# Row size of the conditioning weight ring (`two_rows`): half rows in the first feed-forward block's last early group, whole rows afterwards

A Trainium2 kernel in Tile, reviewed for correctness before it was run.

## The reference

~~~python
import jax, jax.numpy as jnp
from jax import lax
import numpy as np
D_MODEL = 2048
BATCH = 1
SEQ = 256
DEPTH = 1
RET_HEADS = 8
RET_QK_DIM = 128
RET_V_DIM = 256
RET_CHUNK = 128
RET_ROPE_BASE = 10000.0
SWA_Q_HEADS = 32
SWA_KV_HEADS = 8
SWA_HEAD_DIM = 64
SWA_WINDOW = 128
SWA_BLOCK = 128
D_FF = 5632
NORM_EPS = 1e-6
NEG_INF = -1e30
RET_QK_W = RET_HEADS * RET_QK_DIM
RET_V_W = RET_HEADS * RET_V_DIM
SWA_Q_W = SWA_Q_HEADS * SWA_HEAD_DIM
SWA_KV_W = SWA_KV_HEADS * SWA_HEAD_DIM
IN_SIZES = [RET_QK_W, RET_QK_W, RET_V_W, RET_V_W, SWA_Q_W, SWA_KV_W, SWA_KV_W, D_MODEL, D_MODEL]
IN_WIDTH = sum(IN_SIZES)
IN_SPLITS = [int(v) for v in np.cumsum(IN_SIZES)[:-1]]
N_MOD = 9
kernel_name = 'hybrid_retention_swa_macaron_adaln'
def rms_norm(x, gain):
    xf = x.astype(jnp.float32)
    y = xf * lax.rsqrt(jnp.mean(xf * xf, axis=-1, keepdims=True) + NORM_EPS)
    return (y * gain.astype(jnp.float32)).astype(x.dtype)
def modulate(h, shift, scale):
    return h * (1.0 + scale[:, None, :]) + shift[:, None, :]
def swiglu(h, w_gu, w_down):
    gate, up = jnp.split(h @ w_gu, 2, axis=-1)
    return (jax.nn.silu(gate) * up) @ w_down
def rotary(t, pos):
    half = t.shape[-1] // 2
    inv_freq = 1.0 / (RET_ROPE_BASE ** (jnp.arange(half, dtype=jnp.float32) / half))
    ang = pos[:, None] * inv_freq[None, :]
    cos = jnp.cos(ang)[None, :, None, :]
    sin = jnp.sin(ang)[None, :, None, :]
    t1, t2 = t[..., :half], t[..., half:]
    return jnp.concatenate([t1 * cos - t2 * sin, t2 * cos + t1 * sin], axis=-1)
def retention_chunkwise(q, k, v):
    b, s, h, dk = q.shape
    dv = v.shape[-1]
    C = RET_CHUNK
    n = s // C
    log_gamma = jnp.log(1.0 - 2.0 ** (-5.0 - jnp.arange(h, dtype=jnp.float32)))
    idx = jnp.arange(C, dtype=jnp.float32)
    diff = idx[:, None] - idx[None, :]
    intra_decay = jnp.where(diff[None] >= 0,
                            jnp.exp(log_gamma[:, None, None] * jnp.maximum(diff, 0.0)[None]), 0.0)
    k = k * (dk ** -0.5)
    qc = q.reshape(b, n, C, h, dk)
    kc = k.reshape(b, n, C, h, dk)
    vc = v.reshape(b, n, C, h, dv)
    scores = jnp.einsum('bnqhd,bnkhd->bnhqk', qc, kc) * intra_decay[None, None]
    intra = jnp.einsum('bnhqk,bnkhe->bnqhe', scores, vc)
    k_decay = jnp.exp(log_gamma[None, :] * (C - 1.0 - idx[:, None]))
    chunk_kv = jnp.einsum('bnkhd,kh,bnkhe->nbhde', kc, k_decay, vc)
    chunk_decay = jnp.exp(log_gamma * C)[None, :, None, None]
    def step(state, kv):
        return chunk_decay * state + kv, state
    _, prev = lax.scan(step, jnp.zeros((b, h, dk, dv), jnp.float32), chunk_kv)
    q_decay = jnp.exp(log_gamma[None, :] * (idx[:, None] + 1.0))
    cross = jnp.einsum('bnqhd,nbhde->bnqhe', qc, prev) * q_decay[None, None, :, :, None]
    return (intra + cross).reshape(b, s, h, dv)
def swa_with_sinks(q, k, v, sinks):
    b, s, hq, d = q.shape
    hkv = k.shape[2]
    g = hq // hkv
    L = SWA_BLOCK
    n = s // L
    qb = q.reshape(b, n, L, hkv, g, d)
    def band(t):
        tp = jnp.pad(t, ((0, 0), (L, 0), (0, 0), (0, 0)))
        prev = tp[:, :s].reshape(b, n, L, hkv, d)
        cur = t.reshape(b, n, L, hkv, d)
        return jnp.concatenate([prev, cur], axis=2)
    kb, vb = band(k), band(v)
    logits = jnp.einsum('bnqhgd,bnkhd->bnhgqk', qb, kb).astype(jnp.float32) * (d ** -0.5)
    iq = jnp.arange(L)[:, None]
    ik = jnp.arange(2 * L)[None, :]
    rel = iq + L - ik
    blk = jnp.arange(n)[:, None, None]
    valid = (rel >= 0)[None] & (rel < SWA_WINDOW)[None] & (blk * L - L + ik[None] >= 0)
    logits = jnp.where(valid[None, :, None, None], logits, NEG_INF)
    sink = jnp.broadcast_to(sinks.reshape(hkv, g).astype(jnp.float32)[None, None, :, :, None, None],
                            logits.shape[:-1] + (1,))
    probs = jax.nn.softmax(jnp.concatenate([logits, sink], axis=-1), axis=-1)[..., :-1]
    out = jnp.einsum('bnhgqk,bnkhd->bnqhgd', probs.astype(v.dtype), vb)
    return out.reshape(b, s, hq * d)
def token_mixing(h, w_in, w_ret_branch, w_swa_branch, w_out, sinks):
    b, s, _ = h.shape
    rq, rk, rv, rg, sq, sk, sv, gl_ret, gl_swa = jnp.split(h @ w_in, IN_SPLITS, axis=-1)
    pos = jnp.arange(s, dtype=jnp.float32)
    rq = rotary(rq.reshape(b, s, RET_HEADS, RET_QK_DIM).astype(jnp.float32), pos)
    rk = rotary(rk.reshape(b, s, RET_HEADS, RET_QK_DIM).astype(jnp.float32), pos)
    rv = rv.reshape(b, s, RET_HEADS, RET_V_DIM).astype(jnp.float32)
    ro = retention_chunkwise(rq, rk, rv)
    ro = ro * lax.rsqrt(jnp.mean(ro * ro, axis=-1, keepdims=True) + NORM_EPS)
    ro = (jax.nn.silu(rg.astype(jnp.float32)) * ro.reshape(b, s, RET_V_W)).astype(h.dtype)
    y_ret = ro @ w_ret_branch
    so = swa_with_sinks(sq.reshape(b, s, SWA_Q_HEADS, SWA_HEAD_DIM),
                        sk.reshape(b, s, SWA_KV_HEADS, SWA_HEAD_DIM),
                        sv.reshape(b, s, SWA_KV_HEADS, SWA_HEAD_DIM), sinks)
    y_swa = so @ w_swa_branch
    merged = jax.nn.sigmoid(gl_ret) * y_ret + jax.nn.sigmoid(gl_swa) * y_swa
    return merged @ w_out
def setup_inputs(seed: int = 0) -> dict:
    key = jax.random.key(seed)
    ks = jax.random.split(key, 18)
    f32 = jnp.float32
    D = D_MODEL
    def nrm(k, shape, scale):
        return jax.random.normal(k, shape, f32) * scale
    return {
        'x': nrm(ks[0], (BATCH, SEQ, D), 1.0),
        'c': nrm(ks[1], (BATCH, D), 1.0),
        'w_ada': nrm(ks[2], (DEPTH, D, N_MOD * D), 0.5 * D ** -0.5),
        'b_ada': nrm(ks[3], (DEPTH, N_MOD * D), 0.01),
        'norm_ffn1': 1.0 + nrm(ks[4], (DEPTH, D), 0.02),
        'w_ffn1_gu': nrm(ks[5], (DEPTH, D, 2 * D_FF), D ** -0.5),
        'w_ffn1_down': nrm(ks[6], (DEPTH, D_FF, D), D_FF ** -0.5),
        'norm_mix': 1.0 + nrm(ks[7], (DEPTH, D), 0.02),
        'w_in': nrm(ks[8], (DEPTH, D, IN_WIDTH), D ** -0.5),
        'w_ret_branch': nrm(ks[9], (DEPTH, RET_V_W, D), RET_V_W ** -0.5),
        'w_swa_branch': nrm(ks[10], (DEPTH, SWA_Q_W, D), SWA_Q_W ** -0.5),
        'w_out': nrm(ks[11], (DEPTH, D, D), D ** -0.5),
        'sinks': nrm(ks[12], (DEPTH, SWA_Q_HEADS), 1.0),
        'norm_ffn2': 1.0 + nrm(ks[13], (DEPTH, D), 0.02),
        'w_ffn2_gu': nrm(ks[14], (DEPTH, D, 2 * D_FF), D ** -0.5),
        'w_ffn2_down': nrm(ks[15], (DEPTH, D_FF, D), D_FF ** -0.5),
        'norm_final': 1.0 + nrm(ks[16], (D,), 0.02),
    }
def reference(x, c, w_ada, b_ada, norm_ffn1, w_ffn1_gu, w_ffn1_down, norm_mix, w_in,
              w_ret_branch, w_swa_branch, w_out, sinks, norm_ffn2, w_ffn2_gu, w_ffn2_down,
              norm_final):
    b = x.shape[0]
    c_act = jax.nn.silu(c)
    for l in range(DEPTH):
        mod = (c_act @ w_ada[l] + b_ada[l]).reshape(b, N_MOD, D_MODEL)
        h = modulate(rms_norm(x, norm_ffn1[l]), mod[:, 0], mod[:, 1])
        x = x + 0.5 * mod[:, 2][:, None, :] * swiglu(h, w_ffn1_gu[l], w_ffn1_down[l])
        h = modulate(rms_norm(x, norm_mix[l]), mod[:, 3], mod[:, 4])
        x = x + mod[:, 5][:, None, :] * token_mixing(h, w_in[l], w_ret_branch[l], w_swa_branch[l],
                                                      w_out[l], sinks[l])
        h = modulate(rms_norm(x, norm_ffn2[l]), mod[:, 6], mod[:, 7])
        x = x + 0.5 * mod[:, 8][:, None, :] * swiglu(h, w_ffn2_gu[l], w_ffn2_down[l])
    return rms_norm(x, norm_final)
_drawn_inputs = setup_inputs
def setup_inputs(seed=0):
    import zlib
    import numpy as np
    out = dict(_drawn_inputs(seed))
    spreads = {}
    factors = {'b_ada': 6.85,
     'norm_ffn1': 8.0,
     'norm_mix': 8.0,
     'sinks': 64.0,
     'norm_ffn2': 21.86,
     'norm_final': 8.57}
    for name, (base, spread) in spreads.items():
        noise = np.random.default_rng([zlib.crc32(name.encode()), seed]).standard_normal(out[name].shape)
        drawn = base * np.exp(spread * noise) if base else spread * noise
        out[name] = __import__('jax').numpy.asarray(drawn.astype(out[name].dtype))
    for name, factor in factors.items():
        out[name] = (out[name] * factor).astype(out[name].dtype)
    return out
~~~

## The kernel before

This version passed the check below.

Parts that the change does not touch are left out, as marked.

~~~python
from contextlib import ExitStack, nullcontext
import numpy as np
import concourse.bass as bass
import concourse.tile as tile
from concourse import mybir
from concourse._compat import with_exitstack
F32 = mybir.dt.float32
F32R = mybir.dt.float32r
U16 = mybir.dt.uint16
AF = mybir.ActivationFunctionType
ALU = mybir.AluOpType
AX = mybir.AxisListType
PSUM = bass.MemoryType.PSUM
P = 128
S = 256
D = 2048
DFF = 5632
NT = S // P
KD = D // P
KF = DFF // P
CH = 512
KB = 4
EPS = 1e-6
RAWS = 4
EARLY = 8
RH, RDK, RDV = 8, 128, 256
QH, KVH, HD = 32, 8, 64
O_RQ, O_RK, O_RV, O_RG = 0, 1024, 2048, 4096
O_SQ, O_SK, O_SV, O_GR, O_GS = 6144, 8192, 8704, 9216, 11264
C_ID = 0
C_COS = C_ID + P
C_SIN = C_COS + NT * 64
C_MASK = C_SIN + NT * 64
C_DEC = C_MASK + 3 * P
C_END = C_DEC + RH * 2 * P
# ... lines 36 to 90 left out
):
# ... lines 92 to 94 left out
    one = ctx.enter_context(tc.tile_pool(name="one", bufs=1))
    raws = ctx.enter_context(tc.tile_pool(name="raws", bufs=RAWS))
    wsp = ctx.enter_context(tc.tile_pool(name="wsp", bufs=3))
    asp = ctx.enter_context(tc.tile_pool(name="asp", bufs=2))
    slots = ctx.enter_context(tc.tile_pool(name="slots", bufs=4))
    tmp = ctx.enter_context(tc.tile_pool(name="tmp", bufs=5))
    flat = ctx.enter_context(tc.tile_pool(name="flat", bufs=3))
    back = ctx.enter_context(tc.tile_pool(name="back", bufs=4))
    two = ctx.enter_context(tc.tile_pool(name="two", bufs=2))
    psa = ctx.enter_context(tc.tile_pool(name="psa", bufs=4, space=PSUM))
    psm = ctx.enter_context(tc.tile_pool(name="psm", bufs=2, space=PSUM))
    psd = ctx.enter_context(tc.tile_pool(name="psd", bufs=2, space=PSUM))
    HALF = -0.5
    uid = [0]
    def nm(s):
        uid[0] += 1
        return f"{s}_{uid[0]}"
    def acc_bank():
        return psa.tile([P, CH], F32, tag="acc", name=nm("pa"))
    def bank():
        return psm.tile([P, CH], F32, tag="ps", name=nm("ps"))
    def side_bank():
        return psd.tile([P, CH], F32, tag="pd", name=nm("pd"))
    def t512():
        return tmp.tile([P, CH], F32, tag="t512", name=nm("t"))
    def a512():
        return t512()
    def slot():
        return slots.tile([P, KD * S], F32, tag="slot", name=nm("slot"))
    def small(n, tag):
        return two.tile([P, n], F32, tag=tag, name=nm(tag))
    small_c = one.tile([P, C_DEC], F32, tag="small_c", name="small_c")
    ident = small_c[:, C_ID : C_ID + P]
    c_row = one.tile([P, D], F32, tag="row", name="c_row")[0:1, :]
    nc.sync.dma_start(c_row, c)
    b_rows = b_ada.rearrange("(k p) -> k p", p=P)
    rows = t512()
    def small_loads():
        nc.scalar.dma_start(ident, consts[:, C_ID : C_ID + P])
        nc.scalar.dma_start(rows[:, P : 2 * P], b_rows[:P])
        nc.scalar.dma_start(rows[:KD, :P], norm_ffn1[0].rearrange("(k p) -> k p", p=P))
        for i, src in enumerate((norm_mix, norm_ffn2)):
            nc.gpsimd.dma_start(
                rows[i * KD : (i + 1) * KD, 3 * P :], src[0].rearrange("(k p) -> k p", p=P)
            )
        nc.gpsimd.dma_start(rows[: 9 * KD - P, 2 * P : 3 * P], b_rows[P:])
    x_sb = one.tile([P, NT, D], F32, tag="x", name="x_sb")
    eps = one.tile([P, 1], F32, tag="eps", name="eps")
    nc.vector.memset(eps, EPS)
    ones = t512()[0:1, :P]
    nc.vector.memset(ones, 1.0)
    sink_b = one.tile([P, QH], F32, tag="sink", name="sink_b")
    cact = one.tile([P, D], F32, tag="cact", name="cact")
    def spread(j):
        pt = acc_bank()
        nc.tensor.matmul(pt, ones, c_row[:, j * CH : (j + 1) * CH], start=True, stop=True)
        nc.scalar.activation(cact[:, j * CH : (j + 1) * CH], pt, AF.Silu)
    gains = one.tile([P, 3, KD], F32, tag="gains", name="gains")
    bcols = one.tile([P, 9, KD], F32, tag="bcols", name="bcols")
    all_b = bcols.rearrange("p m k -> p (m k)")
    def columns_first():
        pt = bank()
        nc.tensor.transpose(pt[:, :KD], rows[:KD, :P], ident[:KD, :KD])
        nc.tensor.transpose(pt[:, P : 2 * P], rows[:, P : 2 * P], ident)
        nc.scalar.mul(gains[:, 0, :], pt[:, :KD], HALF)
        nc.scalar.copy(all_b[:, :P], pt[:, P : 2 * P])
    def columns_rest():
        pt = bank()
        n, at = 2 * KD, 9 * KD - P
        with tc.issue_after(newest[-1]):
            nc.tensor.transpose(pt[:, :n], rows[:n, 3 * P :], ident[:n, :n])
            nc.tensor.transpose(
                pt[:, P : P + at], rows[:at, 2 * P : 3 * P], ident[:at, :at]
            )
        nc.vector.tensor_copy(gains[:, 1:, :].rearrange("p g k -> p (g k)"), pt[:, :n])
        nc.vector.tensor_copy(all_b[:, P:], pt[:, P : P + at])
        for m in (4, 7):
            nc.vector.tensor_scalar_add(bcols[:, m, :], bcols[:, m, :], 1.0)
    modc = one.tile([P, 9, KD], F32, tag="modc", name="modc")
    AQ = 4
    def ada_load(m, k, w, loads=1):
        src = w_ada[(m * KD + k) * P : (m * KD + k + 1) * P, :]
        for i in range(loads):
            at = slice(i * D // loads, (i + 1) * D // loads)
            nc.sync.dma_start(w[:, at], src[:, at])
    def ada_pass(k, w, sums, q, passes=AQ, first=0):
        n = D // passes
        at = slice(q * n, (q + 1) * n)
        here = w[:, (q - first) * n : (q + 1 - first) * n]
        nc.vector.tensor_tensor_reduce(
            out=here,
            in0=here,
            in1=cact[:, at],
            scale=1.0,
            scalar=0.0,
            op0=ALU.mult,
            op1=ALU.add,
            accum_out=sums[:, k, q : q + 1],
        )
    def ada_sums():
        return two.tile([P, KD, AQ], F32, tag="sums", name=nm("sums"))
    def ada_end(m, ks, sums, i=None, passes=AQ):
        dest = modc[:, m, ks]
        if passes > 1:
            nc.vector.tensor_reduce(
                out=dest, in_=sums[:, ks, :passes], axis=AX.X, op=ALU.add
            )
            nc.vector.tensor_add(dest, dest, bcols[:, m, ks])
        else:
            nc.vector.tensor_add(dest, sums[:, ks, 0], bcols[:, m, ks])
        if i is not None:
            nc.vector.tensor_mul(dest, dest, gains[:, i, ks])
    def raw_row():
        raw = raws.tile([P, KB, CH], F32, tag="raw", name=nm("raw"))
        return raw.rearrange("p k n -> p (k n)")
    def two_rows(both=None):
        both = slot() if both is None else both
        turn = [both[:, i * D // 2 : (i + 1) * D // 2] for i in range(4)]
        def place():
            turn.append(turn.pop(0))
            return turn[-1]
        return place
    own_sums = [
        small_c[:, C_COS : C_COS + KD * AQ].rearrange("p (k q) -> p k q", q=AQ)
    ]
    def conditioning(outputs, place, behind):
        tiles = [(m, k) for m, _, _ in outputs for k in range(KD)]
        held = {}
        step = asked = 0
        def ask(at):
            (m, k), q = tiles[at // AQ], at % AQ
            w = place()
            n = min(w.shape[1] * AQ // D, AQ - q)
            w = w[:, : n * D // AQ]
            c0 = q * D // AQ
            nc.sync.dma_start(
                w, w_ada[(m * KD + k) * P : (m * KD + k + 1) * P, c0 : c0 + n * D // AQ]
            )
            for i in range(n):
                held[at + i] = (w, q)
            return n
        for m, gain, row in outputs:
            sums = own_sums.pop() if own_sums else ada_sums()
            for k in range(KD):
                for q in range(AQ):
                    while asked <= step + pace["ahead"] and asked < AQ * len(tiles):
                        asked += ask(asked)
                    w, first = held.pop(step)
                    if behind is not None and step < 2 * AQ:
                        with tc.issue_after(behind.ins):
                            ada_pass(k, w, sums, q, first=first)
                    else:
                        ada_pass(k, w, sums, q, first=first)
                    step += 1
                    if k == KD - 1 and q == AQ - 1:
                        ada_end(m, slice(0, KD), sums, gain)
                        if row is not None:
                            gate_out(m, row)
                    yield
    def gate_out(m, row):
        ps = bank()
        nc.tensor.transpose(ps[:KD, :P], modc[:, m, :], ident)
        flat = t512()[:KD, :P]
        nc.scalar.mul(flat, ps[:KD, :P], row)
        nc.gpsimd.dma_start(gate_d[m // 3].rearrange("(k p) -> k p", p=P), flat)
    def gate_row():
        return one.tile([P, D], F32, tag="row", name=nm("row"))
    gate_d = [tc.dram_tile([D], F32, name=f"gate_d{i}") for i in range(3)]
    def gate_load(row, m):
        return nc.gpsimd.dma_start(row, gate_d[m // 3][None, :].broadcast_to([P, D]))
    pace = {"steps": iter(()), "rate": 0.0, "due": 0.0, "behind": None}
    def set_pace(outputs, halves, place, ahead):
        assert next(pace["steps"], None) is None
        pace["steps"] = conditioning(outputs, place, pace["behind"])
        pace["rate"] = len(outputs) * KD * AQ / halves
        pace["due"] = 0.0
        pace["ahead"] = ahead
    def tick():
        pace["due"] += pace["rate"]
        while pace["due"] >= 1.0:
            pace["due"] -= 1.0
            next(pace["steps"], None)
    turns = []
    def turn_step():
        for one_turn in list(turns):
            if next(one_turn, turns) is turns:
                turns.remove(one_turn)
    def soon(one_turn):
        next(one_turn)
        turns.append(one_turn)
    side = []
    def step():
        while side:
            try:
                next(side[0])
                break
            except StopIteration:
                side.pop(0)
    def load(w, kb, c0):
        raw = raws.tile([P, KB, CH], F32, tag="raw", name=nm("raw"))
        nc.sync.dma_start(raw, w[c0 // CH, :, kb * KB : (kb + 1) * KB, :])
        return raw
    def products(banks, ah, al, wh, wl, starts, ends, halves=range(NT), seeded=False):
        n = ah.shape[1]
        parts = ((ah, wh), (al, wh), (ah, wl))
        for i, (act, weights) in enumerate(parts):
            for j in range(n):
                for t in halves:
                    product = nc.tensor.matmul(
                        banks[t],
                        act[:, j, t * P : (t + 1) * P],
                        weights[:, j, :],
                        start=starts and i == 0 and j == 0,
                        stop=ends and i == 2 and j == n - 1,
                        skip_group_check=seeded,
                    )
        newest.append(product.ins)
        del newest[:-1]
    def split(pool, tag, src, n, hi_engine="act"):
        k = src.shape[1]
        hi = pool.tile([P, 2, n], F32R, tag=tag + "h", name=nm(tag + "h"))[:, :k, :]
        lo = pool.tile([P, 2, n], F32R, tag=tag + "l", name=nm(tag + "l"))[:, :k, :]
        cast.append(nc.scalar.copy(hi, src).ins)
        del cast[:-1]
        low.append(nc.vector.tensor_sub(lo, src, hi.bitcast(F32)).ins)
        del low[:-1]
        return hi, lo
    cast, low, newest = [], [], []
    def pair_tile():
        return asp.tile([P, 2, CH], F32, tag="a", name=nm("a"))
    class Held:
        def __init__(self):
            self.hi = one.tile([P, KD, S], F32R, tag="hh", name=nm("hh"))
            self.lo = one.tile([P, KD, S], F32R, tag="hl", name=nm("hl"))
        def pair(self, k2):
            return self.hi[:, 2 * k2 : 2 * k2 + 2, :], self.lo[:, 2 * k2 : 2 * k2 + 2, :]
    class Whole:
        def __init__(self, tiles):
            self.tiles = tiles
        def pair(self, k2, home=None):
# ... lines 335 to 337 left out
            if home is None:
                both = pair_tile()
                home = [both[:, i].bitcast(F32R) for i in range(2)]
            hi, lo = (one_half.rearrange("p (k s) -> p k s", k=2) for one_half in home)
            nc.scalar.copy(hi, v)
            nc.vector.tensor_sub(lo, v, hi.bitcast(F32))
            return hi, lo
    class Kept(Whole):
# ... lines 346 to 349 left out
        def pair(self, k2, home=None):
            if k2 < 4:
                return super().pair(k2, home)
            if k2 not in self.made:
                both = self.home[:, k2 - 4, :].rearrange("p (i n) -> p i n", i=2)
                self.made[k2] = super().pair(k2, [both[:, i] for i in range(2)])
            return self.made[k2]
    def gemm_part(act, w, col0s, banks, kb, KT, ahead=None, close=None):
# ... lines 358 to 376 left out
    def home_tile():
        return slots.tile([P, 2, KD * P], F32R, tag="slot", name=nm("home"))
# ... lines 379 to 382 left out
    def at_first_use(make):
        made = []
        def get():
            if not made:
                made.append(make())
            return made[0]
        return get
# ... lines 390 to 400 left out
    def weight_by_parts(w, kb, c0, home=None):
        raw = load(w, kb, c0)
        made = {}
        def high(h):
            if home is None:
                made[h] = [
                    wsp.tile([P, 2, CH], F32R, tag=tag, name=nm(tag)) for tag in ("wh", "wl")
# ... lines 408 to 425 left out
    def turn_by_dma(dest, src, pool=flat, tag="flat"):
        held = {}
        def apart():
            planes = pool.tile([P, CH], F32, tag=tag, name=nm("flat"))
# ... lines 430 to 434 left out
        def turn():
            turned = back.tile([P, 2, KB, P], U16, tag="back", name=nm("back"))
# ... lines 437 to 442 left out
        def together():
            with tc.issue_after(cast[-1]):
                for i in range(2):
                    nc.scalar.copy(into[:, :, :, i], held["turned"][:, i])
        return apart, turn, together
    def rsqrt(v, n):
        r = small(n, f"rs{n}")
# ... lines 450 to 459 left out
    def flat_tile():
        return flat.tile([P, CH], F32, tag="flat", name=nm("flat"))
# ... lines 462 to 529 left out
    def later_by_pairs(work):
# ... lines 531 to 534 left out
        for a in range(0, len(work), 2):
            for which in (1, 2):
                yield
                for parts in work[a : a + 2]:
                    parts[which]()
    def later_by_three(work):
        (a0, t0, m0), (a1, t1, m1), (a2, t2, m2), (a3, t3, m3) = work
# ... lines 542 to 549 left out
    def later_at_once(work):
        for which, steps in enumerate((4, 1, 0)):
            for parts in work:
                parts[which]()
            for _ in range(steps):
                yield
    def swiglu_up(banks_g, banks_u, tiles, ci, parts=None, by_dma=False, behind=None):
        k0 = ci * KB
        dest = tiles[k0 // KD].rearrange("p (k s) -> p k s", s=S)
        kk = k0 % KD
        work = []
        for t in range(NT):
            s = t512()
            g, u = banks_g[t], banks_u[t]
            if parts is not None:
                nc.vector.tensor_add(s, g, parts[0][t])
                nc.vector.tensor_add(parts[1][t], u, parts[1][t])
                g, u = s, parts[1][t]
            with nullcontext() if behind is None else tc.issue_after(behind):
                nc.scalar.activation(s, g, AF.Silu)
            nc.vector.tensor_mul(s, s, u)
            if by_dma:
                work.append(turn_by_dma(dest[:, kk : kk + KB, t * P : (t + 1) * P], s))
                continue
            transpose_to(
# ... lines 575 to 578 left out
        if work:
            turns.append(later(work))
    def ffn_up(held, w, tiles, first, bg=None, turned=(), ahead=None):
        for ci in range(first, DFF // CH):
# ... lines 583 to 586 left out
    ORDERED = {mybir.EngineType.PE, mybir.EngineType.DVE, mybir.EngineType.Activation}
# ... lines 588 to 592 left out
    def down_product(act, w, gate, KT, spare, before, after, parted=False):
# ... lines 594 to 607 left out
        with tc.manual_schedule(engines=ORDERED):
# ... lines 609 to 613 left out
            def place(kb, h):
# ... lines 615 to 621 left out
                return [back.tile([P, CH], F32R, tag="back", name=nm("back")) for _ in range(2)]
            for kb in (a - 2, a - 1, a, b):
                wt = weight(w, kb, c0s[0])
                pairs[kb] = []
                for h in range(2):
                    pairs[kb].append(act.pair(kb * 2 + h, place(kb, h)))
                    products(
                        banks[0], *pairs[kb][h], *wt(h), kb + h == 0, kb == b and h == 1
# ... lines 630 to 690 left out
    ORDER = """
# ... lines 692 to 699 left out
    ON_ACT = (2, 3, 3, 3, 2, 3, 3, 3)
    def into_norm(m_shift, w, c0, c1):
        held = Held()
        banks = []
        ahead = {}
        parts = {}
        def before():
            wt = weight(w, 0, c0, home_views())
            for h in range(2):
                parts[0, h] = wt(h)
        def after(roots, adding, tail):
            gated, added, squared = adding
# ... lines 712 to 716 left out
            def norm(t, kb):
# ... lines 718 to 722 left out
                )
            def turn(t, kb):
                ps[t, kb] = bank(), side_bank()
                for j in range(KB):
# ... lines 727 to 759 left out
            def head(t, kb, h):
# ... lines 761 to 763 left out
                products(
                    banks, *held.pair(k2), *parts[kb, h], k2 == 0, 2 * k2 + 2 == KD, [t]
                )
            whole = {"mul": gated, "add": added, "sq": squared, "tail": lambda i: tail[i]()}
            whole.update({"rs": lambda t: roots[t].root(), "v": lambda t: roots[t].mean()})
            whole.update({"q": lambda t: roots[t].near(), "r": lambda t: roots[t].nearer()})
            block = {"n": norm, "t": turn, "h": high, "l": low, "p": head}
            block["ma"] = lambda t, kb: mods(t, kb, True)
            block["md"] = lambda t, kb: mods(t, kb, False)
            for word in ORDER:
                name = word.rstrip("0123456789")
                if word[0] in "wx":
                    of, h, low_part = word[:-2], int(word[-2]), word[-1] == "d"
                    wide[of][low_part](h)
                    if low_part and of != "x":
                        parts[int(of[1]), h] = wide[of][2][h]
                elif name in whole:
                    whole[name](int(word[len(name) :]))
# ... lines 782 to 788 left out
    tiles = part[:2]
    rows_home = slot()
    ring = [rows_home[:, :D], rows_home[:, D:]]
    beside = [pair_tile() for _ in range(2)]
    behind = [[back.tile([P, CH], F32, tag="back", name=nm("back")) for _ in range(NT)] for _ in range(2)]
# ... lines 794 to 820 left out
    first_raw = raws.tile([P, KB, CH], F32, tag="raw", name=nm("raw"))
# ... lines 822 to 850 left out
    TURNED = 5
    root_row = []
    def roots_in_rows():
        root_row.append(one.tile([P, D], F32, tag="row", name="root_row")[:, :S])
# ... lines 855 to 863 left out
    def normed_columns(k0, nk):
        xt = t512()[:, : nk * S]
        both = xt.rearrange("p (k s) -> p k s", s=S)
        nc.sync.dma_start(both, x_t[k0 : k0 + nk].rearrange("k p s -> p k s"))
        nc.gpsimd.tensor_tensor(
            out=both, in0=both, in1=root_row[0][:, None, :].broadcast_to([P, nk, S]), op=ALU.mult
        )
        return [xt[:, i * S : (i + 1) * S] for i in range(nk)]
# ... lines 872 to 931 left out
        nc.vector.tensor_mul(q, q, v)
        nc.vector.scalar_tensor_tensor(
            out=r, in0=q, scalar=-3.0, in1=r, op0=ALU.add, op1=ALU.mult
        )
        nc.vector.tensor_scalar_add(bcols[:, 1, :], bcols[:, 1, :], 1.0)
        first_x = turned_x(0)
        ada_pass(0, rows_of[0, 0], early[0], 0, 2)
        end_of(1, 0)
        ada_pass(0, rows_of[0, 0], early[0], 1, 2)
        end_of(0, 0)
        h = t512()
        modulated(h[:, :S], 0, first_x[0], 0)
        whole_products(0, h)
        for m in (1, 0):
            for i in range(2):
                ada_pass(1, rows_of[m, 1], early[m], i, 2)
            end_of(m, 1)
        modulated(h[:, S:], 1, first_x[1], 0)
        parts_of_h(held, 0, h)
        whole_products(1, h)
    bounds = (0, 2, 5, 9, 16)
    groups = [range(a, b) for a, b in zip(bounds, bounds[1:])]
    chunks = list(range(2 * EARLY))
    def load_blocks(n, ks):
        raw = raws.tile([P, KB, CH], F32, tag="raw", name=nm("raw"))
        c0 = (n % 2) * DFF + (n // 2) * CH
        nc.sync.dma_start(raw[:, : len(ks), :], gu[c0 // CH, :, ks[0] : ks[-1] + 1, :])
        return raw
    prepared = {}
    def begin(n, ks):
        raw_of = [(load_blocks(n, part), part) for part in (ks[:KB], ks[KB:]) if part]
        pieces = [
            (raw[:, a : a + 2, :], part[a : a + 2])
            for raw, part in raw_of
            for a in range(0, len(part), 2)
        ]
        prepared[n] = [
            (lambda raw=raw, part=part: split(wsp, "w", raw[:, : len(part), :], CH), part)
            for raw, part in pieces
        ]
    def ready(n, ks):
        begin(n, ks)
        made, part = prepared[n][0][0](), prepared[n][0][1]
        prepared[n][0] = (lambda: made, part)
    def open_banks(n, sums):
        seeded = sums and n in moved
        if seeded and n in by_vector:
            added.add(n)
            seeded = False
        banks[n] = [acc_bank() for _ in range(NT)]
        unlinted.discard(n)
        fresh.add(n)
        if seeded:
            unlinted.add(n)
            fresh.discard(n)
            for b, p in zip(banks[n], part_of(n)):
                with tc.issue_after(cast[-1]):
                    nc.scalar.copy(b, p)
    def visit(n, ks, ends, ticks=False, ends_all=False):
        if n not in prepared:
            begin(n, ks)
        if n not in banks:
            open_banks(n, not ends_all)
        for i, (make, part) in enumerate(prepared.pop(n)):
            if ticks and i == KB // 2:
                turn_step()
            a, b = part[0] - ks[0], part[-1] + 1 - ks[0]
            hl = slice(part[0], part[-1] + 1)
            wh, wl = make()
            products(
                banks[n],
                held.hi[:, hl, :],
                held.lo[:, hl, :],
                wh,
                wl,
                n in fresh and a == 0,
                b == len(ks) and ends,
                seeded=n in unlinted,
            )
            if ticks:
                tick()
        fresh.discard(n)
    def to_parts(n):
        for p, b in zip(part_of(n), banks.pop(n)):
            if n in added:
                with tc.issue_after(low[-1]):
                    nc.vector.tensor_add(p, p, b)
                continue
            with tc.issue_after(cast[-1]):
                nc.scalar.copy(p, b)
        added.discard(n)
        moved.add(n)
    ROWS_FFN1 = [(2, None, 0.5), (4, 1, None), (3, None, None)]
    row_ring = []
    def place_row():
        return row_ring[0]() if row_ring else raw_row()
    for g, ks in enumerate(groups):
        final = g == len(groups) - 1
        by_vector = chunks[1::3] if g == 1 else ()
        if final:
            row_ring.append(two_rows(rows_home))
            set_pace(ROWS_FFN1, 192, place_row, AQ)
        order = chunks if (len(groups) - g) % 2 else chunks[::-1]
        coming = iter(()) if final else group(groups[g + 1], 1 if g == 0 else 2)
        due = 0 if final else 2 * len(groups[g + 1])
        stay = () if final else order[-2:]
        for i, n in enumerate(order):
            if g == 0 and n in firsts:
                continue
            visit(n, ks, n not in stay, final, final or (g == len(groups) - 2 and n in stay))
            if g:
                after = [(m, ks) for m in order[i + 1 : i + 2]]
                if not after and not final:
                    after = [(n, groups[g + 1])]
                for m, ms in after:
                    ready(m, ms)
                    if m not in banks and not final:
                        open_banks(m, not (g == len(groups) - 2 and m in stay))
            if final:
                turn_step()
            last = len(order) - 2
            if g == 0:
                by = [min(due, -(-j * due // 12)) for j in (i - 2, i - 1)]
                by = by[1] - by[0]
            else:
                by = (i + 1) * due // last - i * due // last if i < last else i == last
            for _ in range(by + (g == 0 and i == last)):
                next(coming, None)
            if g == 0:
                for m in {2: firsts[:1], 3: (order[2], firsts[1])}.get(i, order[i - 1 : i]):
                    if m not in stay:
                        to_parts(m)
                if i == 3:
                    columns_rest()
                if i == 5:
                    roots_in_rows()
            if n in stay or g == 0:
                continue
            if not final:
                to_parts(n)
            elif n % 2:
                swiglu_up(
                    banks.pop(n - 1),
                    banks.pop(n),
                    tiles,
                    n // 2,
                    (part_of(n - 1), part_of(n)),
                    n // 2 < 6,
                    cast[-1],
                )
    gate = gate_row()
    tiles.append(slot())
    pace["rate"] = (192 - 64) / 117
    pace["ahead"] = AQ
    ffn_up(held, gu, tiles, EARLY, turned=range(EARLY, DFF // CH))
    gate_in = gate_load(gate, 2)
    wi = w_in[0]
    held, head, ahead, *calls = into_norm(3, wi, O_SK, O_SV)
    down_product(Whole(tiles), dn, gate, KF, spare_of(held), *calls)
    x_d = tc.dram_tile([NT, P, D], F32, name="x_d")
    for t in range(NT):
        nc.gpsimd.dma_start(x_d[t], x_sb[:, t, :])
    soft = one.tile([P, NT * D], F32, tag="x", name="soft")
    planes_of = one.tile([P, D], F32, tag="row", name="planes_of")
    RATE_SOFT, RATE_AFTER = 0.25, 0.95
    row_ring.clear()
    set_pace([(7, 2, None), (6, None, None), (5, None, 1.0)], 192 / 0.95, place_row, 2)
    def rows_beside():
        for _ in range(7):
            yield
        row_ring.append(two_rows(one.tile([P, 2 * D], F32, tag="x", name="rows_x")))
        pace["ahead"] = AQ
    def in_chunk(c0):
        return gemm(held, wi, [c0])[0]
    with tc.issue_after(gate_in.ins):
        nc.gpsimd.dma_start(small_c[:, C_COS:], consts[:, C_COS:C_DEC])
        nc.gpsimd.dma_start(sink_b, sinks.broadcast_to([P, QH]))
    kvs = slot()
    skt = kvs[:, : KVH * S].rearrange("p (h s) -> p h s", h=KVH)
    sv = kvs[:, KVH * S : KVH * S + NT * CH].rearrange("p (t n) -> p t n", t=NT)
    b = head
    work = []
    for t in range(NT):
        for g in range(2):
            kd = t512()
            nc.vector.tensor_copy(
                kd.rearrange("p (h a d) -> p h a d", h=4, a=2),
                b[t][:, g * 256 : (g + 1) * 256]
                .rearrange("p (h d) -> p h d", h=4)[:, :, None, :]
                .broadcast_to([P, 4, 2, HD]),
            )
            work.append(
                turn_by_dma(skt[:, g * 4 : g * 4 + 4, t * P : (t + 1) * P], kd)
            )
    turns.append(later_by_three(work))
    b = gemm(held, wi, [O_SV], ahead=ahead)[0]
    for t in range(NT):
        nc.any.tensor_copy(sv[:, t, :], b[t])
    qo = slot().rearrange("p (k s) -> p k s", s=S)
    mask = small_c[:, C_MASK : C_MASK + 3 * P]
    QUADS, HQ = QH // 4, 4
    W3 = 3 * P
    logits = soft[:, : HQ * W3].rearrange("p (h n) -> p h n", h=HQ)
    turned_p = soft[:, HQ * W3 : 2 * HQ * W3].rearrange("p (h b q) -> p h b q", h=HQ, b=3)
    planes = planes_of.bitcast(U16)[:, : 4 * HQ // 2 * W3].rearrange(
        "p (a i n) -> p a i n", a=2, i=2
    )
    halves = [slice(i * HD, (i + 1) * HD) for i in range(2)]
    asked, dec = set(), []
    def quad_weights(g):
        assert g // 2 in asked
        late = [side_bank() for _ in range(2)]
        early_q = [bank() for _ in range(2)]
        with tc.issue_after(newest[-1]), tc.high_priority(offset=300):
            for ps, qs, n in ((late, slice(P, S), S), (early_q, slice(0, P), P)):
                for a in range(2):
                    for i, hs in enumerate(halves):
                        nc.tensor.matmul(
                            ps[i][:, a * n : (a + 1) * n],
                            qo[hs, 2 * g + a, qs], skt[hs, g, :n], start=True, stop=True,
                        )
        by_half = logits.rearrange("p (a i) n -> p a i n", a=2)
        for ps, ns in ((late, slice(P, W3)), (early_q, slice(0, P))):
            n = ns.stop - ns.start
            for i in range(2):
                nc.vector.scalar_tensor_tensor(
                    out=by_half[:, :, i, ns],
                    in0=ps[i][:, : 2 * n].rearrange("p (a n) -> p a n", a=2),
                    scalar=HD**-0.5,
                    in1=mask[:, None, ns].broadcast_to([P, 2, n]),
                    op0=ALU.mult,
                    op1=ALU.add,
                )
        mx, ng, se, sm = (small(2 * HQ, tag) for tag in ("mx", "ng", "se", "sm"))
        m2, n2, s2 = (v.rearrange("p (t i) -> p t i", t=2) for v in (mx, ng, se))
        parts_of = (logits[:, :, :P], logits[:, :, P:])
        for t, of_t in enumerate(parts_of):
            nc.vector.tensor_reduce(out=m2[:, t, :], in_=of_t, axis=AX.X, op=ALU.max)
        sb = sink_b[:, HQ * g : HQ * (g + 1)][:, None, :].broadcast_to([P, 2, HQ])
        nc.vector.tensor_tensor(out=m2, in0=m2, in1=sb, op=ALU.max)
        nc.vector.tensor_scalar(out=ng, in0=mx, scalar1=-1.0, scalar2=None, op0=ALU.mult)
        nc.vector.tensor_tensor(out=s2, in0=n2, in1=sb, op=ALU.add)
        nc.scalar.activation(se, se, AF.Exp)
        for t, of_t in enumerate(parts_of):
            for i in range(HQ):
                z = t * HQ + i
                nc.scalar.activation(
                    of_t[:, i, :], of_t[:, i, :], AF.Exp,
                    bias=ng[:, z : z + 1], accum_out=sm[:, z : z + 1],
                )
        nc.vector.tensor_add(sm, sm, se)
        nc.vector.reciprocal(sm, sm)
        for t, of_t in enumerate(parts_of):
# ... lines 1185 to 1231 left out
    def softmax_heads():
        turned = {}
        for at in range(4 * (QUADS + 1) + 2):
# ... lines 1235 to 1243 left out
            if part == 3 and g >= 1:
                quad_together(turned.pop(g - 1))
                if g == QUADS:
                    dec.append(one.tile([P, D], F32, tag="row", name="dec"))
                    nc.gpsimd.dma_start(dec[0], consts[:, C_DEC:])
            yield
        pace["rate"] = RATE_AFTER
        turns.append(rows_beside())
    for ci in range(4):
        b = in_chunk(O_SQ + ci * CH)
        work = []
        for t in range(NT):
            u = t512()
            nc.any.tensor_copy(u, b[t])
            work.append(turn_by_dma(qo[:, ci * 4 : ci * 4 + 4, t * P : (t + 1) * P], u))
        def asking(ci=ci):
            asked.add(ci)
            if ci == 0:
                pace["rate"] = RATE_SOFT
                side.append(softmax_heads())
        soon(later(work, asking))
    qk = slot().rearrange("p (a h s) -> p a h s", a=2, h=RH)
    kept = set()
    for a, off in ((0, O_RQ), (1, O_RK)):
        for ci in range(2):
            b = in_chunk(off + ci * CH)
            work = []
            for t in range(NT):
# ... lines 1272 to 1290 left out
                nc.vector.tensor_add(u4[:, :, 1, :], u4[:, :, 1, :], v4[:, :, 1, :])
                work.append(
                    turn_by_dma(qk[:, a, ci * 4 : ci * 4 + 4, t * P : (t + 1) * P], u)
                )
# ... lines 1295 to 1356 left out
    for ci in range(4):
        b = in_chunk(O_RG + ci * CH)
        work = []
        for t in range(NT):
            u = t512()
            nc.scalar.activation(u, b[t], AF.Silu)
            nc.vector.tensor_mul(u, u, vo[:, t, ci * CH : (ci + 1) * CH])
            work.append(turn_by_dma(rot[:, ci * 4 : ci * 4 + 4, t * P : (t + 1) * P], u))
        soon(later(work, quick=ci == 3))
    gate = gate_row()
# ... lines 1367 to 1369 left out
    for p in range(2):
# ... lines 1371 to 1379 left out
        for i in range(2):
            for t in range(NT):
# ... lines 1382 to 1385 left out
                if p == 0 or i == 1:
                    work.append(turn_by_dma(dest, m, tmp, "t512"))
                    continue
                transpose_to(dest, lambda j: m[:, j * P : (j + 1) * P], KB)
        soon(later_by_pairs(work) if p == 0 else later_at_once(work))
    gate_load(gate, 5)
    x_sb = one.tile([P, NT, D], F32, tag="x", name="x_sb")
# ... lines 1393 to 1398 left out
    tiles = [slot() for _ in range(3)]
    set_pace([(8, None, 0.5)], 150, two_rows(), AQ)
    pace["due"] = -5.0
    ffn_up(held, w_ffn2_gu[0], tiles, 0, head, range(DFF // CH), ahead)
    gf = one.tile([P, KD * S], F32, tag="hh", name="gf")[:, :D]
    spare = one.tile([P, 2, KD * P], F32R, tag="hl", name="spare")
# ... lines 1405 to 1450 left out
_INS = [
# ... lines 1452 to 1469 left out
_BY_CHUNK = [
# ... lines 1471 to 1479 left out
_OUTS = [((1, S, D), "float32")]
def kernel(**inputs):
# ... lines 1482 to 1497 left out
    for name, v in given.items():
        a = _np.ascontiguousarray(v)
        arrays[f"in_{name}_dram"] = a
        args.append(
            nc.dram_tensor(
# ... lines 1503 to 1505 left out
    for i, (shape, dtype) in enumerate(_OUTS):
        dt = _mybir.dt.from_np(_np.dtype(dtype))
        args.append(nc.dram_tensor(f"out_{i}_dram", shape, dt, kind="ExternalOutput").ap())
# ... lines 1509 to 1514 left out
~~~

## The change

The conditioning stream loads `w_ada` tiles into a small ring and reduces them on the vector engine in quarters, paced between matmuls. The change lets `two_rows` cut its two-row buffer into any number of parts, two whole rows by default. The last early group keeps the four half rows it had. From the remaining feed-forward chunks onward the same buffer is cut into two whole rows, so each `w_ada` tile comes in one larger DMA and there are half as many descriptors and issues.

~~~diff
--- before.py
+++ after.py
@@ -206,11 +206,12 @@
             nc.vector.tensor_mul(dest, dest, gains[:, i, ks])
     def raw_row():
         raw = raws.tile([P, KB, CH], F32, tag="raw", name=nm("raw"))
         return raw.rearrange("p k n -> p (k n)")
-    def two_rows(both=None):
+    def two_rows(both=None, parts=2):
         both = slot() if both is None else both
-        turn = [both[:, i * D // 2 : (i + 1) * D // 2] for i in range(4)]
+        n = 2 * D // parts
+        turn = [both[:, i * n : (i + 1) * n] for i in range(parts)]
         def place():
             turn.append(turn.pop(0))
             return turn[-1]
         return place
@@ -1028,9 +1029,9 @@
     for g, ks in enumerate(groups):
         final = g == len(groups) - 1
         by_vector = chunks[1::3] if g == 1 else ()
         if final:
-            row_ring.append(two_rows(rows_home))
+            row_ring.append(two_rows(rows_home, 4))
             set_pace(ROWS_FFN1, 192, place_row, AQ)
         order = chunks if (len(groups) - g) % 2 else chunks[::-1]
         coming = iter(()) if final else group(groups[g + 1], 1 if g == 0 else 2)
         due = 0 if final else 2 * len(groups[g + 1])
@@ -1080,8 +1081,9 @@
                     cast[-1],
                 )
     gate = gate_row()
     tiles.append(slot())
+    row_ring[0] = two_rows(rows_home)
     pace["rate"] = (192 - 64) / 117
     pace["ahead"] = AQ
     ffn_up(held, gu, tiles, EARLY, turned=range(EARLY, DFF // CH))
     gate_in = gate_load(gate, 2)
~~~

## The check

The check is the build for the chip, then a run in the instruction-level simulator with its race detector on. The run must end, and the outputs must be finite and agree with the reference within bounds. The ways it can end:

A. it passes
B. a data race: two accesses to the same memory (SBUF, PSUM or DRAM) that nothing orders, a PSUM bank conflict among them
C. a semaphore race: a wait that different increments can meet, or an increment or clear that is not ordered with a wait and can change what the wait sees
D. deadlock or hang: instructions wait on each other for ever, whether the build finds the cycle, the simulator stops, or the run times out
E. NaN or inf turns up in an output or on the way
F. wrong values: finite, but they differ from the reference by more than the check allows
G. a read of memory that was never written or still holds another tile's data, or an access out of bounds
H. the build refuses the kernel: no space, an operand or instruction that the hardware rules do not allow, or a check of the builder such as low-precision accumulation
I. the chip stops the program with an error

## The review, before the run

**The ring by itself.** `slot()` is [128, 4096], so `parts=2` gives pieces of 2048 columns and `parts=4` pieces of 1024. In `ask`, `n = min(w.shape[1] * AQ // D, AQ - q)` is 4 or 2 quarters. `raw_row()` already returns 2048 columns, so four-quarter asks were in use before. The index `(q - first) * n` suits both widths.

**Steady state with two whole rows and `ahead` = 4.** Step 0 asks quarters 0–3 and 4–7. At step 4, 8 <= 8 asks quarters 8–11 into piece 0. The passes of steps 0–3 are already traced, so Tile orders the DMA after them. This is safe for `set_pace([(8, None, 0.5)], 150, two_rows(), AQ)`.

**`rows_beside`.** Outstanding data is then in `raws` tiles, and `rows_x` is a fresh tile. The first two places touch nothing pending, and reuse comes four steps after consumption. Safe.

**The switch in mid-stream.** `row_ring[0] = two_rows(rows_home)` re-cuts the same buffer while the `ROWS_FFN1` generator is running. The new ring starts at its piece 0 and ignores what the old ring still holds.

- Ticks before the switch: the last group is k = 9..15. `begin` cuts it into 4 + 3 blocks, hence four parts. 16 visits × 4 parts = 64 ticks at rate 192/192 = 1. `(192 - 64) / 117` agrees.
- Quarters asked: half rows add 2 per ask while `asked <= step + 4`. Step 0 ends with 6, and each even step s ends with s + 6. After step 63, `asked` is 68.
- Pending: quarters 64–67, which are output m = 4, k = 0. They came from asks 32 and 33. With four halves these lie in h0 and h1, columns 0–2047 of `rows_home`.
- Next step, 64: 68 <= 68, so `ask(68)` runs before `held.pop(64)`. The new `place()` returns `both[:, 0:2048]`, which is exactly h0 and h1. The DMA brings in the tile of m = 4, k = 1.

`held[64..67]` still points at h0 and h1. Tile sees a write after a write and then a read, and orders them as traced. There is no race, and every byte is written, so neither the race detector nor the NaN fill objects.

The pass for k = 0 therefore sums the k = 1 weights. It also works in place (`out=here, in0=here`), so steps 68–71 multiply products by `cact` a second time. k = 1 gets the sum of w·cact².

The old four-half ring would have used h2 for ask 34, which was free. Starting the new ring at its second piece would have avoided the clash.

**Size of the damage.** `modc[:, 4, 0:2]` is the mixing norm's scale for 256 of 2048 channels. The conditioning product has a spread near 0.3, so the scale is off by about 0.4 on one eighth of the channels. That is over ten percent of the norm's output in rms. It passes through `w_in`, retention, softmax and the gate m = 5 into the residual. The kernel splits operands into high and low float32r parts, so it aims at far tighter agreement. Nothing becomes infinite.

**Other points checked.**
- Slots: the same `rows_home` tile is reused and no allocation is added.
- Deadlock: each new DMA waits on accesses traced earlier, so no cycle appears.
- Semaphores are all Tile's.
- Build: slices stay inside the 4096 columns, and shapes match on both sides of the DMA.
- PSUM is not touched by the change.
- The second `set_pace` sees the same number of steps as before, since ticks do not depend on ask width.

Least trust: the re-cut of `rows_home` before `ffn_up(held, gu, tiles, EARLY, ...)`.

A 6%, B 2%, C 0.5%, D 2%, E 1%, F 86%, G 1.5%, H 0.8%, I 0.2%

Forecast: F

## The result

The version gave wrong values.

~~~text
output 0 (1, 256, 2048): relative error 2.082e-01 (under 2e-2 is asked for); farthest at (0, 71, 1291): -8.473121643066406 for -32.385372161865234
~~~

## The repair

A later version passed the same check. Against the failing version:

~~~diff
--- before.py
+++ after.py
@@ -205,18 +205,20 @@
         if i is not None:
             nc.vector.tensor_mul(dest, dest, gains[:, i, ks])
     def raw_row():
         raw = raws.tile([P, KB, CH], F32, tag="raw", name=nm("raw"))
         return raw.rearrange("p k n -> p (k n)")
     def two_rows(both=None, parts=2):
         both = slot() if both is None else both
         n = 2 * D // parts
         turn = [both[:, i * n : (i + 1) * n] for i in range(parts)]
+        if parts == 2:
+            turn.reverse()
         def place():
             turn.append(turn.pop(0))
             return turn[-1]
         return place
     own_sums = [
         small_c[:, C_COS : C_COS + KD * AQ].rearrange("p (k q) -> p k q", q=AQ)
     ]
     def conditioning(outputs, place, behind):
         tiles = [(m, k) for m, _, _ in outputs for k in range(KD)]
~~~

## Why

**The lines.** After the last early group the change adds `row_ring[0] = two_rows(rows_home)`. The same memory is cut again while the `ROWS_FFN1` generator still holds data in it. The new ring starts at its first piece, columns 0–2047, and knows nothing of what the old ring has pending.

**The count.**
- The last early group covers k = 9..15. `begin` splits those seven blocks into four parts, so 16 chunks make 64 ticks. The rate is 3 · 16 · 4 / 192 = 1, so steps 0–63 have run at the switch.
- With half rows, each `ask` brings two quarters while `asked <= step + pace["ahead"]`, with `ahead` 4. Step 0 ends with 6 asked, and each later even step s ends with s + 6. After step 63, `asked` is 68.
- That is 34 asks over a ring of four halves. The last two, numbers 32 and 33 from zero, lie in halves 0 and 1. They hold quarters 64–67, the tile m = 4, k = 0.

**The clash.** Step 64 asks before it pops: 68 <= 68, so `ask(68)` calls `place()`. The new ring returns columns 0–2047, exactly halves 0 and 1. The DMA for m = 4, k = 1 overwrites quarters 64–67 before `held.pop(64)` is reached.

Steps 64–67 then reduce the k = 1 weights under k = 0. `ada_pass` also writes its products back (`out=here, in0=here`). Steps 68–71 therefore multiply those products by `cact` again, and k = 1 receives the sum of w·cact².

Two of the sixteen columns of `modc[:, 4, :]` are wrong. They are the scale of the mixing norm for 256 of 2048 channels. Every access is ordered as the code traces it and every byte is written, so nothing objects before the comparison. It reported `relative error 2.082e-01 (under 2e-2 is asked for)`.

**The repair.** `if parts == 2:` with `turn.reverse()` makes the first `place()` return columns 2048–4095. Those were halves 2 and 3, last filled by asks 30 and 31 with quarters 60–63, which steps 60–63 have already reduced. The low piece is next taken at step 68, where 72 <= 72. By then the passes of steps 64–67 are traced, and the DMA is ordered after them.

This cures the fault rather than silencing the check: each weight tile is again reduced from its own data. It does depend on the pending quarters lying in the low half at the switch. A different number of steps before the switch could put them in the high half, where the reversed ring would clash in the same way (not run).

The reversal also reaches the other two-part rings, the `rows_x` one in `rows_beside` and the one for output 8. Each of those starts on a tile of its own in which no pending quarter lies, so the order of its pieces does not matter there.

**Not settled.** The output gives one overall error and one farthest element. It does not show `modc`, and it does not say how the wrong scale grows into 0.208 through the mixing block. That the reversal alone restores agreement supports the account.

## On a chip

Yes: the program itself orders the overwriting DMA before the passes that need the old weights, so a chip that keeps the order would compute the same wrong scale, with no error raised. This rests on the code; no chip run is shown.

## The review in hindsight

The review was right in both cause and letter. The deciding step was to count the state carried across the switch instead of judging each ring alone: "After step 63, `asked` is 68", then "68 <= 68, so `ask(68)` runs before `held.pop(64)`", then that `place()` returns "exactly h0 and h1".

It also saw why the ordering that Tile supplies would hide the clash, since the accesses are ordered as traced and every byte is written. That spoke against a race and an unwritten read. Its remark that starting the new ring at its second piece "would have avoided the clash" is what the repair does.

The estimate of "over ten percent of the norm's output in rms" was a rough figure for an intermediate value. It was enough to exceed the 2e-2 bound, and the measured output error was about 0.21. No flaw that bears on the outcome shows. The remark that reuse in `rows_beside` "comes four steps after consumption" is loose: a piece is asked for again four steps after its first pass, which is the step right after its last one.

## What to carry to other kernels

When a ring over one buffer is replaced or re-cut while a producer runs ahead of its consumer, count what is still pending at the switch and which pieces hold it, then compare with each piece the new ring hands out before that data has been read. Automatic ordering follows the traced order, so an overwrite traced before its reader can pass the race detector and show up as nothing but wrong values. Where the reduction works in place, the second reader of a wrongly shared piece is corrupted as well.
